# A change to a kernel

A Trainium2 kernel in Tile for eight cores. Each change is traced through the code before it is run; then its result is given, and at the end why.

## The reference

~~~python
import math
import jax, jax.numpy as jnp
from jax import lax
import numpy as np
D_MODEL = 1024
BATCH = 1
SEQ = 1024
DEPTH = 1
MEM_LEN = 256
CONV_CH = D_MODEL
CONV_K = 31
DIFF_HEADS = D_MODEL // 128
DIFF_HEAD_DIM = 64
DIFF_V_DIM = 2 * DIFF_HEAD_DIM
DIFF_WIDTH = DIFF_HEADS * DIFF_V_DIM
X_HEADS = 4
X_HEAD_DIM = D_MODEL // X_HEADS
X_WIDTH = X_HEADS * X_HEAD_DIM
N_BRANCH = 3
Q_BLOCK = 128
IN_SIZES = (
    2 * CONV_CH,
    CONV_CH,
    DIFF_WIDTH,
    DIFF_WIDTH,
    DIFF_WIDTH,
    DIFF_WIDTH,
    X_WIDTH,
    X_WIDTH,
    N_BRANCH * D_MODEL,
)
IN_COLS = sum(IN_SIZES)
IN_SPLITS = tuple(int(c) for c in np.cumsum(IN_SIZES)[:-1])
kernel_name = "hybrid_conformer_diffattn_memxattn_gated"
def rms_norm(x, g, eps=1e-6):
    xf = x.astype(jnp.float32)
    y = xf * lax.rsqrt(jnp.mean(xf * xf, axis=-1, keepdims=True) + eps)
    return (y * g.astype(jnp.float32)).astype(x.dtype)
def layer_norm(x, g, b, eps=1e-5):
    xf = x.astype(jnp.float32)
    mu = jnp.mean(xf, axis=-1, keepdims=True)
    xc = xf - mu
    y = xc * lax.rsqrt(jnp.mean(xc * xc, axis=-1, keepdims=True) + eps)
    return (y * g.astype(jnp.float32) + b.astype(jnp.float32)).astype(x.dtype)
def alibi_slopes(n_heads):
    return 2.0 ** (-8.0 * jnp.arange(1, n_heads + 1, dtype=jnp.float32) / n_heads)
def lambda_init_for(layer_idx):
    return 0.8 - 0.6 * math.exp(-0.3 * layer_idx)
def conformer_conv_branch(a_glu, gate, dw, dw_b, ln_g, ln_b, w_proj):
    a, b = jnp.split(a_glu, 2, axis=-1)
    u = a * jax.nn.sigmoid(b)
    u = lax.conv_general_dilated(
        u, dw[:, None, :], window_strides=(1,), padding=[(CONV_K - 1, 0)],
        dimension_numbers=("NWC", "WIO", "NWC"), feature_group_count=CONV_CH) + dw_b
    u = layer_norm(u, ln_g, ln_b)
    u = jax.nn.silu(u) * jax.nn.silu(gate)
    return u @ w_proj
def differential_attention_branch(q, k, v, gate, qn_g, kn_g, lq1, lk1, lq2, lk2,
                                  subln_g, w_proj, lambda_init):
    B, S = q.shape[0], q.shape[1]
    H, d = DIFF_HEADS, DIFF_HEAD_DIM
    nb = S // Q_BLOCK
    q = rms_norm(q.reshape(B, S, H, 2, d), qn_g)
    k = rms_norm(k.reshape(B, S, H, 2, d), kn_g)
    kt = k.transpose(0, 2, 3, 1, 4)
    vt = v.reshape(B, S, H, DIFF_V_DIM).transpose(0, 2, 1, 3)
    qb = q.reshape(B, nb, Q_BLOCK, H, 2, d).transpose(1, 0, 3, 4, 2, 5)
    lam = (jnp.exp(jnp.sum(lq1.astype(jnp.float32) * lk1.astype(jnp.float32)))
           - jnp.exp(jnp.sum(lq2.astype(jnp.float32) * lk2.astype(jnp.float32)))
           + lambda_init)
    slopes = alibi_slopes(H)
    scale = DIFF_HEAD_DIM ** -0.5
    kpos = jnp.arange(S)
    def one_block(args):
        qblk, t0 = args
        tpos = t0 + jnp.arange(Q_BLOCK)
        dist = (tpos[:, None] - kpos[None, :]).astype(jnp.float32)
        bias = -slopes[:, None, None] * dist
        s = jnp.einsum("bhmqd,bhmkd->bhmqk", qblk, kt).astype(jnp.float32) * scale
        s = s + bias[None, :, None]
        s = jnp.where(dist >= 0, s, -jnp.inf)
        p = jax.nn.softmax(s, axis=-1)
        a = (p[:, :, 0] - lam * p[:, :, 1]).astype(vt.dtype)
        return jnp.einsum("bhqk,bhkd->bhqd", a, vt)
    o = lax.map(one_block, (qb, jnp.arange(nb) * Q_BLOCK))
    o = o.transpose(1, 0, 3, 2, 4).reshape(B, S, H, DIFF_V_DIM)
    o = rms_norm(o, subln_g) * (1.0 - lambda_init)
    o = o.reshape(B, S, DIFF_WIDTH) * jax.nn.silu(gate)
    return o @ w_proj
def memory_cross_attention_branch(q, gate, mem_h, w_mem_kv, qn_g, kn_g, w_proj):
    B, S = q.shape[0], q.shape[1]
    M = mem_h.shape[1]
    k, v = jnp.split(mem_h @ w_mem_kv, 2, axis=-1)
    q = rms_norm(q.reshape(B, S, X_HEADS, X_HEAD_DIM), qn_g)
    k = rms_norm(k.reshape(B, M, X_HEADS, X_HEAD_DIM), kn_g)
    v = v.reshape(B, M, X_HEADS, X_HEAD_DIM)
    s = jnp.einsum("bshd,bmhd->bhsm", q, k).astype(jnp.float32) * (X_HEAD_DIM ** -0.5)
    p = jax.nn.softmax(s, axis=-1).astype(v.dtype)
    o = jnp.einsum("bhsm,bmhd->bshd", p, v).reshape(B, S, X_WIDTH) * jax.nn.silu(gate)
    return o @ w_proj
def setup_float32(seed: int = 0) -> dict:
    key = jax.random.key(0)
    ks = jax.random.split(key, 24)
    f32 = jnp.float32
    L, D = DEPTH, D_MODEL
    def nrm(k, shape, scale):
        return jax.random.normal(k, shape, f32) * scale
    def gain(k, shape):
        return 1.0 + 0.05 * jax.random.normal(k, shape, f32)
    return {
        "x": jax.random.normal(ks[0], (BATCH, SEQ, D), f32),
        "mem": jax.random.normal(ks[1], (BATCH, MEM_LEN, D), f32),
        "norm_g": gain(ks[2], (L, D)),
        "mem_norm_g": gain(ks[3], (L, D)),
        "w_in": nrm(ks[4], (L, D, IN_COLS), D ** -0.5),
        "conv_dw": nrm(ks[5], (L, CONV_K, CONV_CH), CONV_K ** -0.5),
        "conv_dw_b": nrm(ks[6], (L, CONV_CH), 0.02),
        "conv_ln_g": gain(ks[7], (L, CONV_CH)),
        "conv_ln_b": nrm(ks[8], (L, CONV_CH), 0.02),
        "w_conv_proj": nrm(ks[9], (L, CONV_CH, D), CONV_CH ** -0.5),
        "diff_qn_g": gain(ks[10], (L, DIFF_HEAD_DIM)),
        "diff_kn_g": gain(ks[11], (L, DIFF_HEAD_DIM)),
        "lambda_q1": nrm(ks[12], (L, DIFF_HEAD_DIM), 0.1),
        "lambda_k1": nrm(ks[13], (L, DIFF_HEAD_DIM), 0.1),
        "lambda_q2": nrm(ks[14], (L, DIFF_HEAD_DIM), 0.1),
        "lambda_k2": nrm(ks[15], (L, DIFF_HEAD_DIM), 0.1),
        "diff_subln_g": gain(ks[16], (L, DIFF_V_DIM)),
        "w_diff_proj": nrm(ks[17], (L, DIFF_WIDTH, D), DIFF_WIDTH ** -0.5),
        "w_mem_kv": nrm(ks[18], (L, D, 2 * X_WIDTH), D ** -0.5),
        "x_qn_g": gain(ks[19], (L, X_HEAD_DIM)),
        "x_kn_g": gain(ks[20], (L, X_HEAD_DIM)),
        "w_x_proj": nrm(ks[21], (L, X_WIDTH, D), X_WIDTH ** -0.5),
        "w_out": nrm(ks[22], (L, D, D), D ** -0.5),
    }
def reference_float32(x, mem, norm_g, mem_norm_g, w_in, conv_dw, conv_dw_b, conv_ln_g, conv_ln_b,
              w_conv_proj, diff_qn_g, diff_kn_g, lambda_q1, lambda_k1, lambda_q2, lambda_k2,
              diff_subln_g, w_diff_proj, w_mem_kv, x_qn_g, x_kn_g, w_x_proj, w_out):
    B, S, D = x.shape
    for l in range(DEPTH):
        h = rms_norm(x, norm_g[l])
        mem_h = rms_norm(mem, mem_norm_g[l])
        (c_glu, c_gate, d_q, d_k, d_v, d_gate, x_q, x_gate, merge) = jnp.split(
            h @ w_in[l], IN_SPLITS, axis=-1)
        y_conv = conformer_conv_branch(c_glu, c_gate, conv_dw[l], conv_dw_b[l],
                                       conv_ln_g[l], conv_ln_b[l], w_conv_proj[l])
        y_diff = differential_attention_branch(
            d_q, d_k, d_v, d_gate, diff_qn_g[l], diff_kn_g[l], lambda_q1[l], lambda_k1[l],
            lambda_q2[l], lambda_k2[l], diff_subln_g[l], w_diff_proj[l], lambda_init_for(l))
        y_mem = memory_cross_attention_branch(x_q, x_gate, mem_h, w_mem_kv[l],
                                              x_qn_g[l], x_kn_g[l], w_x_proj[l])
        g = jax.nn.sigmoid(merge.reshape(B, S, N_BRANCH, D))
        y = g[:, :, 0] * y_conv + g[:, :, 1] * y_diff + g[:, :, 2] * y_mem
        x = x + y @ w_out[l]
    return x
_drawn_inputs = setup_float32
def setup_float32(seed=0):
    import zlib
    import numpy as np
    out = dict(_drawn_inputs(seed))
    spreads = {}
    factors = {'mem_norm_g': 8.0,
     'conv_dw_b': 7.5,
     'conv_ln_g': 15.86,
     'conv_ln_b': 41.654,
     'diff_qn_g': 4.55,
     'diff_kn_g': 4.884,
     'lambda_q1': 3.276,
     'lambda_q2': 200.0,
     'diff_subln_g': 13.503,
     'x_qn_g': 8.0,
     'x_kn_g': 8.0}
    for name, (base, spread) in spreads.items():
        noise = np.random.default_rng([zlib.crc32(name.encode()), seed]).standard_normal(out[name].shape)
        drawn = base * np.exp(spread * noise) if base else spread * noise
        out[name] = __import__('jax').numpy.asarray(drawn.astype(out[name].dtype))
    for name, factor in factors.items():
        out[name] = (out[name] * factor).astype(out[name].dtype)
    return out
def setup_inputs():
    return {k: jnp.asarray(v).astype(jnp.bfloat16) for k, v in setup_float32(0).items()}
def reference(**inputs):
    out = reference_float32(**{k: v.astype(jnp.float32) for k, v in inputs.items()})
    return jax.tree.map(lambda v: v.astype(jnp.bfloat16), out)
~~~

## The kernel

This version passes the check below.

~~~python
import numpy as np
import concourse.bass as bass
from concourse import mybir
BF = mybir.dt.bfloat16
F32 = mybir.dt.float32
H16 = mybir.dt.float16
AF = mybir.ActivationFunctionType
OP = mybir.AluOpType
AX = mybir.AxisListType
G8 = ("core_a", "core_b", "hbm")
GROUPS = [list(range(8))]
SET_N = "natural_log_exp_and_others"
SET_S = "silu_and_others"
def input_shard_spec():
    return {
        "conv_dw": (None, None, G8),
        "conv_dw_b": (None, G8),
    }
def kernel(tc, ins, outs):
    nc = tc.nc
    out = outs[0]
    ds = bass.ds
    slopes = nc.inline_tensor(
        np.repeat((2.0 ** -np.arange(1, 9)).astype(np.float32)[:, None], 128, 1), name="slopes"
    )
    with (
        tc.sbuf_pool(name="persist", bufs=1) as P,
        tc.sbuf_pool(name="work", bufs=2) as W,
        tc.psum_pool(name="psum", bufs=1) as PS,
        tc.manual_schedule(),
    ):
        def mm(dt=F32):
            return PS.tile([128, 512] if dt == F32 else [128, 1024], dt, name="mm", tag="mm", bufs=3)
        def big(dt=F32):
            return PS.tile([128, 1024] if dt == F32 else [128, 2048], dt, name="s", tag="s", bufs=2)
        pid = nc.sync.partition_id()
        hoff = (pid // 2) * 256
        c128 = pid * 128
        pe_half = nc.tensor.partition_id() % 2
        hT = P.tile([128, 2, 8, 8, 64], H16, name="hT", tag="hT")
        cin = P.tile([128, 8, 2, 128], BF, name="cin")
        xin = P.tile([128, 8, 2, 64], BF, name="xin")
        din = P.tile([128, 8, 128], BF, name="din")
        xo = P.tile([128, 1024], BF, name="xo")
        xrows = ins["x"][0].rearrange("(h t) f -> h t f", h=2)
        for h in range(2):
            nc.sync.dma_start(out=xo[64 * h:64 * h + 64], in_=xrows[h, ds(pid * 64, 64)])
        memn = P.tile([128, 2, 1024], BF, name="memn", tag="e4", bufs=2)
        nc.sync.dma_start(out=memn[:], in_=ins["mem"][0].rearrange("(b p) f -> p b f", p=128))
        win = ins["w_in"][0].rearrange("(k p) c -> p k c", p=128)
        wkv = ins["w_mem_kv"][0].rearrange("(k p) c -> p k c", p=128)
        def load_w(name, src, width=128):
            t = P.tile([128, 8, width], BF, name=name, tag=f"w{width}", bufs=7 if width == 128 else 4)
            nc.sync.dma_start(out=t[:], in_=src)
            return t
        wxk = load_w("wxk", wkv[:, :, ds(hoff, 256)], 256)
        wxv = load_w("wxv", wkv[:, :, ds(1024 + hoff, 256)], 256)
        wb = load_w("wb", win[:, :, ds(1024 + c128, 128)])
        slope = P.tile([128, 1], F32, name="slope")
        nc.sync.dma_start(out=slope[:], in_=slopes[ds(pid, 1), :].rearrange("a p -> p a"))
        ident = P.tile([128, 128], BF, name="ident")
        nc.gpsimd.memset(ident[:], 1.0)
        nc.gpsimd.affine_select(out=ident[:], in_=ident[:], compare_op=OP.is_equal, fill=0.0, base=0,
                                pattern=[[-1, 128]], channel_multiplier=1)
        idh = P.tile([128, 128], H16, name="idh")
        nc.gpsimd.tensor_copy(idh[:], ident[:])
        eps6 = P.tile([128, 1], F32, name="eps6")
        nc.gpsimd.memset(eps6[:], 1e-6)
        eps5 = P.tile([128, 1], F32, name="eps5")
        nc.gpsimd.memset(eps5[:], 1e-5)
        vec = P.tile([128, 72], F32, name="vec")
        cols = {}
        def col(key):
            return vec[:, cols[key][0]:cols[key][0] + cols[key][1]]
        def vrows(specs, base):
            n = sum(k for _, _, k, _ in specs)
            t = P.tile([n, 128], BF, name=f"vr{base}")
            r0 = 0
            for eng, key, k, srcs in specs:
                w = 128 // len(srcs)
                for j, src in enumerate(srcs):
                    eng.dma_start(out=t[r0:r0 + k, w * j:w * j + w], in_=src)
                cols[key] = (base + r0, k)
                r0 += k
            return t, n
        def vk(key):
            return [ins[key][0].rearrange("(k p) -> k p", p=128)]
        vrA, nA = vrows([(nc.scalar, "norm_g", 8, vk("norm_g")), (nc.scalar, "mem_norm_g", 8, vk("mem_norm_g")),
                         (nc.scalar, "x_kn_g", 2, vk("x_kn_g"))], 0)
        nc.scalar.preload_act_table_set(SET_N)
        vrB, nB = vrows([(nc.scalar, "conv_dw", 31, [ins["conv_dw"][0]]), (nc.scalar, "conv_dw_b", 1, vk("conv_dw_b")),
                         (nc.gpsimd, "conv_ln_g", 8, vk("conv_ln_g")), (nc.gpsimd, "conv_ln_b", 8, vk("conv_ln_b")),
                         (nc.gpsimd, "x_qn_g", 2, vk("x_qn_g")), (nc.gpsimd, "diff_subln_g", 1, vk("diff_subln_g")),
                         (nc.gpsimd, "diff_qn_g", 1, [ins["diff_qn_g"][:]] * 2),
                         (nc.gpsimd, "diff_kn_g", 1, [ins["diff_kn_g"][:]] * 2)], nA)
        o256 = P.tile([128, 128], BF, name="o256")
        nc.gpsimd.memset(o256[:], 1.0 / 256)
        ng, mg, xkg = col("norm_g"), col("mem_norm_g"), col("x_kn_g")
        def rstd(dst, src, scale, eps):
            nc.scalar.activation(dst, src, AF.Ln, bias=eps[:], scale=scale)
            nc.scalar.activation(dst, dst, AF.Exp, scale=-0.5)
        with tc.collective(
            replica_groups=GROUPS,
            shared_outs=[hT[:], cin[:], xin[:], din[:]],
            sems=6,
            stream="main",
        ) as cc:
            sems = list(cc.sems)
            def bcast(dst, src, cc=cc, sems=sems, **pat):
                s = sems.pop(0)
                inc = cc.remote_dma_broadcast_einops(dst, src, remote_sem=s, **pat)
                cc.wait_inc(s, inc, acquire=[dst])
            pv = mm(BF)
            nc.tensor.transpose(pv[:, 0:nA], vrA[:], ident[0:nA, 0:nA])
            nc.vector.tensor_copy(vec[:, 0:nA], pv[:, 0:nA])
            junk = P.tile([128, 1024], BF, name="junk", tag="vn")
            ss = P.tile([128, 1], F32, name="ss")
            xh = P.tile([128, 1024], H16, name="xh", tag="xh")
            hs = P.tile([128, 2, 8, 64], H16, name="hs")
            nc.vector.tensor_tensor_reduce(junk[:], xo[:], xo[:], 1.0, 0.0, OP.mult, OP.add, ss[:])
            rstd(ss[:], ss[:], 1.0 / 1024, eps6)
            nc.vector.tensor_scalar(xh[:], xo[:], ss[:], None, OP.mult)
            ph = mm(H16)
            for k in range(8):
                nc.tensor.transpose(ph[:, k * 128:(k + 1) * 128], xh[:, k * 128:(k + 1) * 128], idh[:])
            phv = ph[:].rearrange("p (k h t) -> p k h t", k=8, h=2)
            for h in range(2):
                nc.vector.tensor_tensor(hs[:, h], phv[:, :, h], ng.unsqueeze(2).broadcast_to([128, 8, 64]), OP.mult)
                bcast(hT[:, h], hs[:, h], repeat="R p k t -> S p R k t")
            hown = P.tile([128, 8, 2, 64], H16, name="hown")
            for h in range(2):
                nc.gpsimd.tensor_copy(hown[:, :, h], hs[:, h])
            hown = hown[:].rearrange("p k h t -> p k (h t)")
            wa = P.tile([128, 8, 128], BF, name="wa", tag="w128", bufs=7)
            nc.vector.memset(wa[:, 0, 0:1], 0.0)
            nc.sync.dma_start(out=wa[:], in_=win[:, :, ds(c128, 128)])
            wcg = load_w("wcg", win[:, :, ds(2048 + c128, 128)])
            wdg = load_w("wdg", win[:, :, ds(6144 + c128, 128)])
            wxg = load_w("wxg", win[:, :, ds(8192 + hoff, 256)], 256)
            wq = load_w("wq", win[:, :, ds(3072 + c128, 128)])
            wk = load_w("wk", win[:, :, ds(4096 + c128, 128)])
            wv = load_w("wv", win[:, :, ds(5120 + c128, 128)])
            wxq = load_w("wxq", win[:, :, ds(7168 + hoff, 256)], 256)
            def load_big(src, n, tag="wbig", bufs=6):
                t = P.tile([128, 8, 512], BF, name="wbig", tag=tag, bufs=bufs)
                nc.sync.dma_start(out=t[:], in_=src[:, :, n * 512:(n + 1) * 512])
                return t
            wm = [[load_big(win[:, :, 9216 + 1024 * i:10240 + 1024 * i], n) for n in range(2)] for i in range(3)]
            wov = ins["w_out"][0].rearrange("(k p) c -> p k c", p=128)
            wp = {}
            for key in ("w_x_proj", "w_conv_proj"):
                for n in range(2):
                    wp[key, n] = load_big(ins[key][0].rearrange("(k p) c -> p k c", p=128), n)
            wo = [load_w(f"wo{n}", wov[:, :, n * 256:(n + 1) * 256], 256) for n in range(4)]
            mh = P.tile([128, 2, 1024], H16, name="mh", tag="e4", bufs=2)
            mT = P.tile([128, 8, 256], H16, name="mT", tag="e4", bufs=2)
            mss = P.tile([128, 2], F32, name="mss")
            junk2 = P.tile([128, 1024], BF, name="junk2", tag="kT")
            for b in range(2):
                nc.scalar.activation(junk2[:], memn[:, b], AF.Square, accum_out=mss[:, b:b + 1])
            rstd(mss[:], mss[:], 1.0 / 1024, eps6)
            pm = big(H16)
            for b in range(2):
                nc.vector.tensor_scalar(mh[:, b], memn[:, b], mss[:, b:b + 1], None, OP.mult)
            for k in range(8):
                for b in range(2):
                    nc.tensor.transpose(pm[:, k * 256 + b * 128:k * 256 + (b + 1) * 128],
                                        mh[:, b, k * 128:(k + 1) * 128], idh[:])
            for k in range(8):
                src = pm[:, k * 256:(k + 1) * 256]
                if k % 2:
                    nc.vector.tensor_scalar(mT[:, k], src, mg[:, k:k + 1], None, OP.mult)
                else:
                    nc.scalar.activation(mT[:, k], src, AF.Copy, scale=mg[:, k:k + 1])
            def norm256(pss, n, gcol, dst):
                pn = mm()
                for d in range(2):
                    sq = W.tile([128, 512], BF, name="sq")
                    nc.scalar.activation(sq[:, :n], pss[d], AF.Square)
                    nc.tensor.matmul(pn[:, :n], lhsT=o256[:], rhs=sq[:, :n], start=d == 0, stop=d == 1)
                rr = W.tile([128, 512], F32, name="rr")
                rstd(rr[:, :n], pn[:, :n], 1.0, eps6)
                for d in range(2):
                    nc.vector.scalar_tensor_tensor(dst[:, d], pss[d], gcol[:, d:d + 1], rr[:, :n], OP.mult, OP.mult)
            xkT = P.tile([128, 2, 256], H16, name="xkT")
            xvn = P.tile([128, 2, 256], BF, name="xvn")
            xkr = W.tile([128, 512], F32, name="xkr", tag="sb")
            def mem_k():
                pk = mm()
                for d in range(2):
                    for k in range(8):
                        nc.tensor.matmul(pk[:, d * 256:(d + 1) * 256], lhsT=wxk[:, k, d * 128:(d + 1) * 128],
                                         rhs=mT[:, k], start=k == 0, stop=k == 7)
                nc.vector.tensor_copy(xkr[:], pk[:])
            def mem_v():
                pvv = mm()
                for b in range(2):
                    for k in range(8):
                        nc.tensor.matmul(pvv[:, b * 256:(b + 1) * 256], lhsT=mT[:, k, b * 128:(b + 1) * 128],
                                         rhs=wxv[:, k], start=k == 0, stop=k == 7)
                nc.vector.tensor_copy(xvn[:].rearrange("p a b -> p (a b)"), pvv[:])
            pv2 = mm(BF)
            nc.tensor.transpose(pv2[:, 0:nB], vrB[:], ident[0:nB, 0:nB])
            nc.vector.tensor_copy(vec[:, nA:nA + nB], pv2[:, 0:nB])
            cb, lng, lnb, kg = col("conv_dw_b"), col("conv_ln_g"), col("conv_ln_b"), col("diff_kn_g")
            xqg = P.tile([128, 2], F32, name="xqg")
            sg, qg = P.tile([128, 1], F32, name="sg"), P.tile([128, 1], F32, name="qg")
            dwb = P.tile([128, 31], F32, name="dwb")
            cb2 = P.tile([128, 2], F32, name="cb2")
            for rr_ in range(2):
                for cc_ in range(2):
                    nc.vector.tensor_copy(cb2[64 * cc_:64 * cc_ + 64, rr_:rr_ + 1], cb[64 * rr_:64 * rr_ + 64, :])
            nc.vector.tensor_scalar(dwb[:], col("conv_dw"), 0.5, None, OP.mult)
            nc.vector.tensor_scalar(qg[:], col("diff_qn_g"), -0.125, None, OP.mult)
            nc.vector.tensor_scalar(xqg[:], col("x_qn_g"), 1.0 / 16, None, OP.mult)
            nc.vector.tensor_scalar(sg[:], col("diff_subln_g"), 0.8, None, OP.mult)
            u = P.tile([128, 30 + 1024], BF, name="u")
            nc.gpsimd.memset(u[:, 0:30], 0.0)
            bo = P.tile([128, 128], BF, name="bo")
            nc.gpsimd.memset(bo[:], 0.0)
            nc.gpsimd.memset(bo[0:64, 0:64], 1.0 / 64)
            nc.gpsimd.memset(bo[64:128, 64:128], 1.0 / 64)
            o128 = P.tile([128, 128], BF, name="o128")
            nc.gpsimd.memset(o128[:], 1.0 / 128)
            o1k = P.tile([128, 128], BF, name="o1k")
            nc.gpsimd.memset(o1k[:], 1.0 / 1024)
            qz = P.tile([128, 2, 1024], H16, name="qz", tag="qz")
            nc.gpsimd.memset(qz[64:128, 0], 0.0)
            nc.gpsimd.memset(qz[0:64, 1], 0.0)
            lam4 = P.tile([128, 4, 64], BF, name="lam4")
            for i, nm in enumerate(("lambda_q1", "lambda_k1", "lambda_q2", "lambda_k2")):
                nc.gpsimd.dma_start(out=lam4[:, i], in_=ins[nm][0].partition_broadcast(128))
            diagw = P.tile([128, 32, 128], BF, name="diagw", tag="diagw")
            for k in range(31):
                nc.gpsimd.tensor_scalar(diagw[:, k], ident[:], dwb[:, k:k + 1], 1.0, OP.mult, OP.mult)
            biasT = P.tile([128, 1024], F32, name="biasT")
            nc.gpsimd.iota(biasT[:], pattern=[[-1, 1024]], base=896, channel_multiplier=1,
                           allow_small_or_imprecise_dtypes=True)
            nc.gpsimd.tensor_scalar(biasT[:], biasT[:], slope[:], 0.0, OP.mult, OP.add)
            nc.gpsimd.affine_select(out=biasT[:], in_=biasT[:], compare_op=OP.is_ge, fill=1e30, base=896,
                                    pattern=[[-1, 1024]], channel_multiplier=1)
            for n in range(2):
                wp["w_diff_proj", n] = load_big(ins["w_diff_proj"][0].rearrange("(k p) c -> p k c", p=128), n,
                                                *((("diagw", 1),) if n == 0 else ((),))[0])
            def proj(w, h, ps):
                for k in range(8):
                    nc.tensor.matmul(ps, lhsT=w[:, k], rhs=hT[:, h, :, k, :], start=k == 0, stop=k == 7)
                return ps
            nc.scalar.preload_act_table_set(SET_S)
            cpk = P.tile([128, 8, 2, 128], BF, name="cpk")
            cpv = cpk[:].rearrange("p s c (h t) -> p s c h t", h=2)
            dgs = P.tile([128, 1024], BF, name="dgs")
            xgs = P.tile([128, 2, 512], BF, name="xgs")
            ths = []
            for h in range(2):
                ps = proj(wb, h, mm()[:])
                th = W.tile([128, 512], BF, name="th", tag="g", bufs=2)
                nc.scalar.activation(th[:], ps, AF.Tanh, scale=0.5)
                ths.append(th)
                (mem_k, mem_v)[h]()
            for h in range(2):
                ps = proj(wa, h, mm()[:])
                nc.vector.scalar_tensor_tensor(u[:, 30 + h * 512:30 + (h + 1) * 512], ths[h][:], 1.0, ps, OP.add, OP.mult)
            for h in range(2):
                ps = proj(wcg, h, mm()[:])
                nc.scalar.activation(cpv[:, :, 1, h, :], ps.rearrange("p (s t) -> p s t", s=8), AF.Silu)
            for h in range(2):
                ps = proj(wdg, h, mm()[:])
                nc.scalar.activation(dgs[:, h * 512:(h + 1) * 512], ps, AF.Silu)
            def xproj(w, d, ps, k0=0, k1=8):
                for k in range(k0, k1):
                    nc.tensor.matmul(ps, lhsT=w[:, k, d * 128:(d + 1) * 128],
                                     rhs=hT[:, ds(pe_half, 1), :, k, :].rearrange("p a r t -> p (a r) t"),
                                     start=k == 0, stop=k == 7)
                return ps
            for d in range(2):
                ps = xproj(wxg, d, mm()[:])
                nc.scalar.activation(xgs[:, d], ps, AF.Silu)
            nc.scalar.preload_act_table_set(SET_N)
            pc = [big() for _ in range(2)]
            for k in range(31):
                for hc in range(2):
                    for ht in range(2):
                        ch, tp = slice(64 * hc, 64 * hc + 64), slice(64 * ht, 64 * ht + 64)
                        nc.tensor.matmul(pc[hc][tp, 0:512], lhsT=diagw[ch, k, ch],
                                         rhs=u[ch, ht * 512 + k:ht * 512 + k + 512],
                                         start=k == 0, stop=k == 30)
            for hc in range(2):
                for ht in range(2):
                    ch, tp = slice(64 * hc, 64 * hc + 64), slice(64 * ht, 64 * ht + 64)
                    src = pc[hc][tp, 0:512].rearrange("p (s t) -> p s t", s=8)
                    if hc == 0:
                        nc.scalar.activation(cpv[ch, :, 0, ht, :], src, AF.Identity, bias=cb2[tp, hc:hc + 1])
                    else:
                        nc.vector.tensor_scalar(cpv[ch, :, 0, ht, :], src, cb2[tp, hc:hc + 1], None, OP.add)
            bcast(cin[:], cpk[:], rearrange="R p S c t -> S p R c t")
            lj = P.tile([128, 64], F32, name="lj")
            ld = P.tile([128, 2], F32, name="ld")
            for i in range(2):
                nc.vector.tensor_tensor_reduce(lj[:], lam4[:, 2 * i], lam4[:, 2 * i + 1], 1.0, 0.0, OP.mult, OP.add,
                                               ld[:, i:i + 1])
            nc.scalar.activation(ld[:], ld[:], AF.Exp)
            nlam = P.tile([128, 1], F32, name="nlam")
            nc.vector.tensor_tensor(nlam[:], ld[:, 1:2], ld[:, 0:1], OP.subtract)
            nc.vector.tensor_scalar(nlam[:], nlam[:], -0.2, None, OP.add)
            kT = P.tile([128, 1024], H16, name="kT", tag="kT")
            vn = P.tile([128, 8, 128], BF, name="vn", tag="vn")
            sqs = {}
            def qk_a(w, h, ps):
                proj(w, h, ps)
                sq = W.tile([128, 512], BF, name="sq")
                nc.scalar.activation(sq[:], ps, AF.Square)
                return sq
            def qk_b(isq, h, ps, sq):
                sl = slice(h * 512, (h + 1) * 512)
                pn = PS.tile([128, 512], F32, name="po", tag="po", bufs=1)
                nc.tensor.matmul(pn[:], lhsT=bo[:], rhs=sq[:], start=True, stop=True)
                rr = W.tile([128, 512], F32, name="rr")
                rstd(rr[:], pn[:], 1.0, eps6)
                if isq:
                    for m in range(2):
                        p = slice(64 * m, 64 * m + 64)
                        nc.vector.scalar_tensor_tensor(qz[p, m, sl], ps[p, :], qg[p, :], rr[p, :], OP.mult, OP.mult)
                else:
                    nc.vector.scalar_tensor_tensor(kT[:, sl], ps, kg, rr[:], OP.mult, OP.mult)
            def v_a(hv):
                ps = proj(wv, hv, mm()[:])
                vt = W.tile([128, 512], BF, name="sq")
                nc.scalar.activation(vt[:], ps, AF.Copy)
                return vt
            def v_b(hv, vt):
                pt = mm(BF)
                for b in range(4):
                    nc.tensor.transpose(pt[:, b * 128:(b + 1) * 128], vt[:, b * 128:(b + 1) * 128], ident[:])
                nc.vector.tensor_copy(vn[:, 4 * hv:4 * hv + 4].rearrange("p a b -> p (a b)"), pt[:, 0:512])
            todo = [(wq, True, 0, lambda: big()[:, 0:512]), (wk, False, 0, lambda: big()[:, 0:512]),
                    (wq, True, 1, lambda: mm()[:]), (wk, False, 1, lambda: mm()[:])]
            prev = None
            for w, isq, h, alloc in todo:
                ps = alloc()
                sq = qk_a(w, h, ps)
                if prev:
                    qk_b(*prev)
                prev = (isq, h, ps, sq)
            vt0 = v_a(0)
            qk_b(*prev)
            vt1 = v_a(1)
            v_b(0, vt0)
            xqT = P.tile([128, 2, 512], H16, name="xqT")
            xqp = {}
            def xq_part(d):
                xqp[d] = xproj(wxq, d, mm()[:])
                if d == 1:
                    norm256([xqp[0], xqp[1]], 512, xqg, xqT)
            xact = P.tile([128, 8, 2, 64], BF, name="xact")
            pT = P.tile([128, 2, 512], BF, name="pT", tag="pT")
            mst = {}
            def mem_S(b2):
                ps = mm()
                mx = W.tile([128, 2], F32, name="mx")
                l = W.tile([128, 2], F32, name="l")
                r = W.tile([128, 2], F32, name="r")
                pe = W.tile([128, 2, 256], BF, name="pe")
                pd = W.tile([128, 2, 128], BF, name="pd")
                for bb in range(2):
                    b = 2 * b2 + bb
                    for d in range(2):
                        nc.tensor.matmul(ps[:, bb * 256:(bb + 1) * 256], lhsT=xqT[:, d, b * 128:(b + 1) * 128],
                                         rhs=xkT[:, d], start=d == 0, stop=d == 1)
                nc.vector.tensor_reduce(mx[:], ps[:].rearrange("p (a b) -> p a b", a=2), AX.X, OP.max, negate=True)
                for bb in range(2):
                    nc.scalar.activation(pe[:, bb], ps[:, bb * 256:(bb + 1) * 256], AF.Exp,
                                         bias=mx[:, bb:bb + 1], accum_out=l[:, bb:bb + 1])
                nc.vector.reciprocal(r[:], l[:])
                for bb in range(2):
                    nc.vector.tensor_scalar(pd[:, bb], ident[:], r[:, bb:bb + 1], None, OP.mult)
                mst[b2] = (pe, pd)
            def mem_P(b2):
                pe, pd = mst[b2]
                pt = mm()
                for bb in range(2):
                    for kb in range(2):
                        nc.tensor.matmul(pt[:, kb * 256 + bb * 128:kb * 256 + (bb + 1) * 128],
                                         lhsT=pe[:, bb, kb * 128:(kb + 1) * 128], rhs=pd[:, bb],
                                         start=True, stop=True)
                nc.scalar.activation(pT[:, :, b2 * 256:(b2 + 1) * 256],
                                     pt[:].rearrange("p (a b) -> p a b", a=2), AF.Copy)
            def mem_V():
                for d in range(2):
                    ps = mm()
                    for kb in range(2):
                        nc.tensor.matmul(ps[:], lhsT=xvn[:, kb, d * 128:(d + 1) * 128], rhs=pT[:, kb],
                                         start=kb == 0, stop=kb == 1)
                    nc.vector.tensor_tensor(xact[:, :, d, :], ps[:].rearrange("p (s t) -> p s t", s=8),
                                            xgs[:, d].rearrange("p (s t) -> p s t", s=8), OP.mult)
                bcast(xin[:], xact[:], rearrange="R p S d t -> S p R d t")
                x_gather()
            mraw = P.tile([128, 3, 1024], BF, name="mraw")
            mps = {}
            def merge(i, n, part, on_act):
                if part == 0:
                    mps[i, n] = mm()
                ps = mps[i, n]
                for k in range(4 * part, 4 * part + 4):
                    nc.tensor.matmul(ps[:], lhsT=hown[:, k], rhs=wm[i][n][:, k], start=k == 0, stop=k == 7)
                if part == 0:
                    return
                dst = mraw[:, i, n * 512:(n + 1) * 512]
                if on_act:
                    nc.scalar.activation(dst, ps[:], AF.Copy)
                else:
                    nc.vector.tensor_copy(dst, ps[:])
            c1 = P.tile([128, 8, 128], F32, name="c1", tag="e4", bufs=2)
            cq = P.tile([128, 8, 128], BF, name="cq", tag="xh")
            lst = P.tile([128, 3, 128], F32, name="lst")
            def ln_a():
                nc.scalar.activation(cq[:], cin[:, :, 0], AF.Square)
            def ln_b():
                ps = mm()
                for r in range(8):
                    nc.tensor.matmul(ps[:, 0:128], lhsT=o1k[:], rhs=cin[:, r, 0], start=r == 0, stop=r == 7)
                for r in range(8):
                    nc.tensor.matmul(ps[:, 128:256], lhsT=o1k[:], rhs=cq[:, r], start=r == 0, stop=r == 7)
                nc.vector.tensor_copy(lst[:, 0], ps[:, 0:128])
                nc.vector.tensor_tensor(lst[:, 1], lst[:, 0], lst[:, 0], OP.mult)
                nc.vector.tensor_tensor(lst[:, 1], ps[:, 128:256], lst[:, 1], OP.subtract)
                nc.vector.tensor_scalar(lst[:, 1], lst[:, 1], 0.0, None, OP.max)
                rstd(lst[:, 1], lst[:, 1], 1.0, eps5)
                g = nc.gpsimd
                g.tensor_tensor(c1[:], cin[:, :, 0], lst[:, 0:1].broadcast_to([128, 8, 128]), OP.subtract)
                g.tensor_tensor(c1[:], c1[:], lst[:, 1:2].broadcast_to([128, 8, 128]), OP.mult)
                g.tensor_tensor(c1[:], c1[:], lng.unsqueeze(2).broadcast_to([128, 8, 128]), OP.mult)
                g.tensor_tensor(c1[:], c1[:], lnb.unsqueeze(2).broadcast_to([128, 8, 128]), OP.add)
            dact = P.tile([128, 8, 2, 64], BF, name="dact")
            ops_ = [None]
            st = {}
            def att_S(i):
                nk = 128 * (i + 1)
                pss = []
                for m in range(2):
                    ps = big()
                    for c in range(0, nk, 512):
                        n = min(512, nk - c)
                        nc.tensor.matmul(ps[:, c:c + n], lhsT=qz[:, m, i * 128:(i + 1) * 128], rhs=kT[:, c:c + n],
                                         start=True, stop=True)
                    pss.append(ps)
                st[i] = [pss]
            def att_X(i):
                nk = 128 * (i + 1)
                mn = W.tile([128, 2], F32, name="mn")
                l = W.tile([128, 2], F32, name="al")
                pm = []
                for m in range(2):
                    ps = st[i][0][m]
                    sb = W.tile([128, 1024], F32, name="sb", tag="sb")
                    nc.vector.tensor_tensor_reduce(sb[:, :nk], ps[:, :nk], biasT[:, 1024 - nk:], 1.0, 3e38,
                                                   OP.add, OP.min, mn[:, m:m + 1])
                    pb = W.tile([128, 1024], BF, name=f"pb{m}")
                    nc.scalar.activation(pb[:, :nk], sb[:, :nk], AF.Exp, scale=-1.0, bias=mn[:, m:m + 1],
                                         accum_out=l[:, m:m + 1])
                    pm.append(pb)
                st[i] = [pm, l]
            def att_B(i):
                nk = 128 * (i + 1)
                pm, l = st[i]
                r = W.tile([128, 2], F32, name="ar")
                nc.vector.reciprocal(r[:], l[:])
                nc.vector.tensor_tensor(r[:, 1:2], r[:, 1:2], nlam[:], OP.mult)
                a = W.tile([128, 1024], BF, name="t2")
                nc.vector.tensor_scalar(a[:, :nk], pm[1][:, :nk], r[:, 1:2], None, OP.mult)
                nc.vector.scalar_tensor_tensor(a[:, :nk], pm[0][:, :nk], r[:, 0:1], a[:, :nk], OP.mult, OP.add)
                st[i].append(a)
            def att_C(i):
                a = st[i][2]
                pt = mm(BF)
                for j in range(i + 1):
                    nc.tensor.transpose(pt[:, j * 128:(j + 1) * 128], a[:, j * 128:(j + 1) * 128], ident[:])
                aT = W.tile([128, 8, 128], BF, name="aT")
                nc.scalar.activation(aT[:, :i + 1], pt[:, :128 * (i + 1)].rearrange("p (j q) -> p j q", q=128), AF.Copy)
                st[i].append(aT)
            def att_D(i):
                aT = st[i][3]
                if i % 4 == 0:
                    ops_[0] = PS.tile([128, 512], F32, name="po", tag="po", bufs=1)
                po = ops_[0]
                for j in range(i + 1):
                    nc.tensor.matmul(po[:, (i % 4) * 128:(i % 4 + 1) * 128], lhsT=vn[:, j], rhs=aT[:, j],
                                     start=j == 0, stop=j == i)
            def att_N(h):
                sl = slice(h * 512, (h + 1) * 512)
                po = ops_[0]
                sq = W.tile([128, 512], BF, name="sq")
                nc.scalar.activation(sq[:], po[:], AF.Square)
                pn = mm()
                nc.tensor.matmul(pn[:], lhsT=o128[:], rhs=sq[:], start=True, stop=True)
                rr = W.tile([128, 512], F32, name="rr")
                rstd(rr[:], pn[:], 1.0, eps6)
                oT = W.tile([128, 512], BF, name="oT", tag="g", bufs=2)
                nc.vector.scalar_tensor_tensor(oT[:], po[:], sg[:], rr[:], OP.mult, OP.mult)
                nc.vector.tensor_tensor(dact[:, :, h, :], oT[:].rearrange("p (s t) -> p s t", s=8),
                                        dgs[:, sl].rearrange("p (s t) -> p s t", s=8), OP.mult)
                if h == 1:
                    bcast(din[:], dact[:].rearrange("p s h t -> p s (h t)"), rearrange="R p S t -> S p R t")
            cact = P.tile([128, 8, 128], BF, name="cact")
            xiv = P.tile([128, 8, 128], BF, name="xiv", tag="pT")
            acts = {"w_conv_proj": cact, "w_x_proj": xiv, "w_diff_proj": din}
            pps = {}
            def x_gather():
                for h in range(2):
                    nc.gpsimd.tensor_copy(
                        xiv[:].rearrange("p (j d) (h t) -> p j d h t", d=2, h=2)[:, :, :, h],
                        xin[:].rearrange("p (j h) d t -> p j h d t", h=2)[:, :, h])
            def pproj(key, n):
                ps = big()[:, 0:512] if key == "w_x_proj" else mm()[:]
                for k in range(8):
                    nc.tensor.matmul(ps, lhsT=acts[key][:, k], rhs=wp[key, n][:, k], start=k == 0, stop=k == 7)
                pps[key, n] = ps
            L = lambda f, *a: (lambda: f(*a))
            v_b(1, vt1)
            norm256([xkr[:, 0:256], xkr[:, 256:512]], 256, xkg, xkT)
            def merge_q(i, n, on_act):
                return [L(merge, i, n, part, on_act) for part in range(2)]
            queue = [L(xq_part, 0), L(xq_part, 1)]
            queue += merge_q(0, 0, True) + [L(mem_S, 0)] + merge_q(0, 1, False) + [L(mem_S, 1), ln_a, ln_b]
            queue += merge_q(1, 0, True) + [L(mem_P, 0), L(mem_P, 1)] + merge_q(1, 1, False) + [mem_V]
            queue += merge_q(2, 0, True) + merge_q(2, 1, False)
            budget = [(2, 0), (1, 1), (2, 1), (1, 1), (2, 1), (2, 1), (2, 1), (2, 1), (0, 0)]
            def take(n):
                for _ in range(n):
                    if queue:
                        queue.pop(0)()
            for i in range(9):
                if i < 8:
                    att_S(i)
                if i > 0:
                    att_B(i - 1)
                if i < 8:
                    att_X(i)
                take(budget[i][0])
                if i > 0:
                    att_C(i - 1)
                take(budget[i][1])
                if i > 0:
                    att_D(i - 1)
                if i == 4:
                    att_N(0)
            att_N(1)
            take(len(queue))
            pproj("w_x_proj", 0)
            pproj("w_x_proj", 1)
            nc.scalar.preload_act_table_set(SET_S)
            nc.scalar.activation(c1[:], c1[:], AF.Silu)
            nc.vector.tensor_tensor(cact[:], c1[:], cin[:, :, 1], OP.mult)
            for i in (2, 0, 1):
                nc.scalar.activation(mraw[:, i], mraw[:, i], AF.Tanh, scale=0.5)
            ya = P.tile([128, 2, 512], F32, name="ya", tag="e4", bufs=2)
            yt = W.tile([128, 2, 512], F32, name="yt", tag="sb")
            yb = P.tile([128, 1024], BF, name="yb", tag="kT")
            def combine(key, mi, n):
                sl = slice(n * 512, (n + 1) * 512)
                first = key == "w_x_proj"
                dst = ya[:, n] if first else yt[:, n]
                nc.vector.scalar_tensor_tensor(dst, mraw[:, mi, sl], 1.0, pps[key, n], OP.add, OP.mult)
                if key == "w_conv_proj":
                    nc.vector.tensor_tensor(ya[:, n], ya[:, n], yt[:, n], OP.add)
                elif key == "w_diff_proj":
                    nc.vector.tensor_tensor(yb[:, sl], ya[:, n], yt[:, n], OP.add)
            for key, mi in (("w_x_proj", 2), ("w_conv_proj", 0), ("w_diff_proj", 1)):
                for n in range(2):
                    if key != "w_x_proj":
                        pproj(key, n)
                    combine(key, mi, n)
        yT = P.tile([128, 8, 128], BF, name="yT", tag="qz")
        for n in range(2):
            pt = mm(BF)
            for j in range(4):
                k = 4 * n + j
                nc.tensor.transpose(pt[:, j * 128:(j + 1) * 128], yb[:, k * 128:(k + 1) * 128], ident[:])
            nc.scalar.activation(yT[:, 4 * n:4 * n + 4], pt[:, 0:512].rearrange("p (j q) -> p j q", q=128), AF.Copy)
        oact = P.tile([128, 4, 256], BF, name="oact", tag="vn")
        oall = P.tile([128, 4, 8, 256], BF, name="oall", tag="hT")
        outv = out[0].rearrange("(h r t) f -> h t r f", h=2, r=8)
        with tc.collective(replica_groups=GROUPS, shared_outs=[oall[:]], sems=4, stream="outs") as cc2:
            sems2 = list(cc2.sems)
            for n in range(4):
                ps = mm()
                for k in range(8):
                    nc.tensor.matmul(ps[:, 0:256], lhsT=yT[:, k], rhs=wo[n][:, k], start=k == 0, stop=k == 7)
                nc.vector.scalar_tensor_tensor(oact[:, n], ps[:, 0:256], 0.5, xo[:, n * 256:(n + 1) * 256],
                                               OP.mult, OP.add)
                bcast(oall[:, n], oact[:, n], cc2, sems2, repeat="R p f -> S p R f")
                for h in range(2):
                    nc.sync.dma_start(out=outv[h, :, :, n * 256:(n + 1) * 256], in_=oall[64 * h:64 * h + 64, n])
~~~

## The check

Each version is built for the chip and then run in the instruction-level simulator with its race detector on. The run must end, and the outputs must be finite and agree with the reference within bounds. A version can fail by a data race, a semaphore race, a deadlock, NaN or inf, wrong values, a read of memory that it has not written, or a refusal by the build. The simulator fills memory that was never written with NaN and refuses most reads of bytes that still belong to an earlier tile. Tile gives a tile its slot at its first write; tiles of one tag take their slots in the order in which the code first writes them, while other ready work may be reordered; a deadlock over slots is found when the kernel is built.

## Change 1, to the kernel above

~~~diff
--- before.py
+++ after.py
@@ -116,7 +116,7 @@
             junk = P.tile([128, 1024], BF, name="junk", tag="vn")
             ss = P.tile([128, 1], F32, name="ss")
             xh = P.tile([128, 1024], H16, name="xh", tag="xh")
-            hs = P.tile([128, 2, 8, 64], H16, name="hs")
+            hs = P.tile([128, 2, 8, 64], H16, name="hs", tag="hs")
             nc.vector.tensor_tensor_reduce(junk[:], xo[:], xo[:], 1.0, 0.0, OP.mult, OP.add, ss[:])
             rstd(ss[:], ss[:], 1.0 / 1024, eps6)
             nc.vector.tensor_scalar(xh[:], xo[:], ss[:], None, OP.mult)
@@ -346,13 +346,13 @@
             qk_b(*prev)
             vt1 = v_a(1)
             v_b(0, vt0)
-            xqT = P.tile([128, 2, 512], H16, name="xqT")
+            xqT = P.tile([128, 2, 512], H16, name="xqT", tag="xqT")
             xqp = {}
             def xq_part(d):
                 xqp[d] = xproj(wxq, d, mm()[:])
                 if d == 1:
                     norm256([xqp[0], xqp[1]], 512, xqg, xqT)
-            xact = P.tile([128, 8, 2, 64], BF, name="xact")
+            xact = P.tile([128, 8, 2, 64], BF, name="xact", tag="hs")
             pT = P.tile([128, 2, 512], BF, name="pT", tag="pT")
             mst = {}
             def mem_S(b2):
@@ -501,7 +501,7 @@
                                         dgs[:, sl].rearrange("p (s t) -> p s t", s=8), OP.mult)
                 if h == 1:
                     bcast(din[:], dact[:].rearrange("p s h t -> p s (h t)"), rearrange="R p S t -> S p R t")
-            cact = P.tile([128, 8, 128], BF, name="cact")
+            cact = P.tile([128, 8, 128], BF, name="cact", tag="xqT")
             xiv = P.tile([128, 8, 128], BF, name="xiv", tag="pT")
             acts = {"w_conv_proj": cact, "w_x_proj": xiv, "w_diff_proj": din}
             pps = {}
@@ -510,66 +510,81 @@
                     nc.gpsimd.tensor_copy(
                         xiv[:].rearrange("p (j d) (h t) -> p j d h t", d=2, h=2)[:, :, :, h],
                         xin[:].rearrange("p (j h) d t -> p j h d t", h=2)[:, :, h])
-            def pproj(key, n):
-                ps = big()[:, 0:512] if key == "w_x_proj" else mm()[:]
-                for k in range(8):
-                    nc.tensor.matmul(ps, lhsT=acts[key][:, k], rhs=wp[key, n][:, k], start=k == 0, stop=k == 7)
-                pps[key, n] = ps
+            ya = P.tile([128, 2, 512], F32, name="ya", tag="e4", bufs=2)
+            yt = P.tile([128, 2, 512], F32, name="yt", tag="yt")
+            def pproj(key, n, part):
+                if part == 0:
+                    pps[key, n] = mm()
+                ps = pps[key, n]
+                for k in range(4 * part, 4 * part + 4):
+                    nc.tensor.matmul(ps[:], lhsT=acts[key][:, k], rhs=wp[key, n][:, k], start=k == 0, stop=k == 7)
+                if part == 1 and key != "w_diff_proj":
+                    nc.vector.tensor_copy((ya if key == "w_x_proj" else yt)[:, n], ps[:])
+            def conv_act():
+                nc.scalar.activation(yt[:].rearrange("p a b -> p (a b)"), c1[:].rearrange("p a b -> p (a b)"),
+                                     AF.Exp, scale=-1.0)
+                e = yt[:].rearrange("p a b -> p (a b)")
+                nc.gpsimd.tensor_tensor(c1[:], c1[:], cin[:, :, 1], OP.mult)
+                nc.vector.tensor_scalar(e, e, 1.0, None, OP.add)
+                nc.vector.reciprocal(e, e)
+                nc.vector.tensor_tensor(cact[:].rearrange("p a b -> p (a b)"), e,
+                                        c1[:].rearrange("p a b -> p (a b)"), OP.mult)
             L = lambda f, *a: (lambda: f(*a))
             v_b(1, vt1)
             norm256([xkr[:, 0:256], xkr[:, 256:512]], 256, xkg, xkT)
             def merge_q(i, n, on_act):
                 return [L(merge, i, n, part, on_act) for part in range(2)]
-            queue = [L(xq_part, 0), L(xq_part, 1)]
-            queue += merge_q(0, 0, True) + [L(mem_S, 0)] + merge_q(0, 1, False) + [L(mem_S, 1), ln_a, ln_b]
-            queue += merge_q(1, 0, True) + [L(mem_P, 0), L(mem_P, 1)] + merge_q(1, 1, False) + [mem_V]
-            queue += merge_q(2, 0, True) + merge_q(2, 1, False)
-            budget = [(2, 0), (1, 1), (2, 1), (1, 1), (2, 1), (2, 1), (2, 1), (2, 1), (0, 0)]
-            def take(n):
-                for _ in range(n):
-                    if queue:
-                        queue.pop(0)()
-            for i in range(9):
+            xq_part(0)
+            fill = {
+                (0, 0): [L(xq_part, 1)],
+                (1, 0): merge_q(0, 0, True), (1, 1): [L(mem_S, 0)],
+                (2, 0): merge_q(0, 1, True)[:1], (2, 1): [L(mem_S, 1)] + merge_q(0, 1, True)[1:],
+                (3, 0): merge_q(1, 0, True)[:1] + [L(mem_P, 0)],
+                (3, 1): merge_q(1, 0, True)[1:] + [L(mem_P, 1), ln_a],
+                (4, 0): merge_q(1, 1, True)[:1] + [mem_V], (4, 1): [ln_b] + merge_q(1, 1, True)[1:],
+                (5, 0): merge_q(2, 0, True)[:1], (5, 1): merge_q(2, 0, True)[1:],
+                (6, 0): merge_q(2, 1, True)[:1] + [conv_act], (6, 1): merge_q(2, 1, True)[1:],
+                (7, 0): [L(pproj, "w_x_proj", 0, 0)], (7, 1): [L(pproj, "w_x_proj", 0, 1)],
+                (8, 0): [L(pproj, "w_x_proj", 1, 0)], (8, 1): [L(pproj, "w_x_proj", 1, 1)],
+                (9, 0): [L(pproj, "w_conv_proj", 0, 0)], (9, 1): [],
+            }
+            for i in range(10):
                 if i < 8:
                     att_S(i)
-                if i > 0:
-                    att_B(i - 1)
+                if i > 1:
+                    att_C(i - 2)
                 if i < 8:
                     att_X(i)
-                take(budget[i][0])
-                if i > 0:
-                    att_C(i - 1)
-                take(budget[i][1])
-                if i > 0:
-                    att_D(i - 1)
-                if i == 4:
+                for f in fill.get((i, 0), []):
+                    f()
+                if i > 1:
+                    att_D(i - 2)
+                if i == 5:
                     att_N(0)
+                if 0 < i < 9:
+                    att_B(i - 1)
+                for f in fill.get((i, 1), []):
+                    f()
             att_N(1)
-            take(len(queue))
-            pproj("w_x_proj", 0)
-            pproj("w_x_proj", 1)
+            pproj("w_conv_proj", 0, 1)
+            pproj("w_conv_proj", 1, 0)
+            pproj("w_conv_proj", 1, 1)
             nc.scalar.preload_act_table_set(SET_S)
-            nc.scalar.activation(c1[:], c1[:], AF.Silu)
-            nc.vector.tensor_tensor(cact[:], c1[:], cin[:, :, 1], OP.mult)
             for i in (2, 0, 1):
                 nc.scalar.activation(mraw[:, i], mraw[:, i], AF.Tanh, scale=0.5)
-            ya = P.tile([128, 2, 512], F32, name="ya", tag="e4", bufs=2)
-            yt = W.tile([128, 2, 512], F32, name="yt", tag="sb")
             yb = P.tile([128, 1024], BF, name="yb", tag="kT")
-            def combine(key, mi, n):
+            yd = W.tile([128, 2, 512], F32, name="yd", tag="sb")
+            for n in range(2):
                 sl = slice(n * 512, (n + 1) * 512)
-                first = key == "w_x_proj"
-                dst = ya[:, n] if first else yt[:, n]
-                nc.vector.scalar_tensor_tensor(dst, mraw[:, mi, sl], 1.0, pps[key, n], OP.add, OP.mult)
-                if key == "w_conv_proj":
-                    nc.vector.tensor_tensor(ya[:, n], ya[:, n], yt[:, n], OP.add)
-                elif key == "w_diff_proj":
-                    nc.vector.tensor_tensor(yb[:, sl], ya[:, n], yt[:, n], OP.add)
-            for key, mi in (("w_x_proj", 2), ("w_conv_proj", 0), ("w_diff_proj", 1)):
-                for n in range(2):
-                    if key != "w_x_proj":
-                        pproj(key, n)
-                    combine(key, mi, n)
+                nc.vector.scalar_tensor_tensor(ya[:, n], mraw[:, 2, sl], 1.0, ya[:, n], OP.add, OP.mult)
+                nc.vector.scalar_tensor_tensor(yt[:, n], mraw[:, 0, sl], 1.0, yt[:, n], OP.add, OP.mult)
+                nc.gpsimd.tensor_tensor(ya[:, n], ya[:, n], yt[:, n], OP.add)
+            for n in range(2):
+                sl = slice(n * 512, (n + 1) * 512)
+                pproj("w_diff_proj", n, 0)
+                pproj("w_diff_proj", n, 1)
+                nc.vector.scalar_tensor_tensor(yd[:, n], mraw[:, 1, sl], 1.0, pps["w_diff_proj", n][:], OP.add, OP.mult)
+                nc.vector.tensor_tensor(yb[:, sl], ya[:, n], yd[:, n], OP.add)
         yT = P.tile([128, 8, 128], BF, name="yT", tag="qz")
         for n in range(2):
             pt = mm(BF)
~~~

### Trace

1. The diff, hunk by hunk.
- `hs` gets tag `"hs"`.
- `xqT` gets its own tag; `xact` joins tag `"hs"`.
- `cact` joins tag `"xqT"`.
- `ya` (tag `e4`) and `yt` (now pool `P`, own tag) move up. `pproj` is split in halves, uses `mm()` and evacuates to `ya` or `yt`. `conv_act` replaces the Silu with Exp, add, reciprocal and product.
- The queue becomes the table `fill`. The attention loop runs 10 trips, with C and D two trips behind S.
- The tail has `yd` in tag `sb`, in-place combines, and a Pool add.

2. Does `xact` overwrite `hs` while it is in use? Both are 2 × 8 × 64 × 2 = 2048 bytes. `hs` is read by `bcast(hT[:, h], hs[:, h], ...)` and by `nc.gpsimd.tensor_copy(hown[:, :, h], hs[:, h])`. `xact` is first written in `mem_V`, slot (4, 0), long after both in program order. A release depends on all accessors, so the write waits for the sends and the two copies. Neither of those waits for `xact`, so there is no cycle.

3. `cact` in `xqT`'s slot: 8 × 128 × 2 = 2048 bytes, equal to 2 × 512 × 2. `xqT` is written in `xq_part(1)` at (0, 0) and last read by `mem_S(1)` at (2, 1). `cact` is first written at (6, 0). Closed by that ordering.

4. Tag `e4`, two slots, first writes in order: `memn`, `mh`, `mT`, `c1`, `ya`. `c1` takes `mh`'s slot and `ya` takes `mT`'s. `ya` is first written at (7, 1); `mT` was last read by `mem_k` and `mem_v`. `c1` keeps its slot through `conv_act`. No wait points backward.

5. Space: the old `yt` lived in `sb`, so the new `yt` adds 4096 bytes. `xact` and `cact` losing their own slots gives back 2048 + 2048. `yd` reuses `sb` at 4096 bytes, the same width as `sb`. Net growth is zero.

6. Loop by hand.
- i = 0: S(0), X(0), `xq_part(1)`.
- i = 1: S(1), X(1), two halves of merge (0,0), B(0), `mem_S(0)`.
- i = 2: S(2), C(0), X(2), half merge, D(0), B(1), `mem_S(1)`, other half.
- i = 5: S(5), C(3), X(5), half merge, D(3), `att_N(0)`, B(4), other half.
- i = 9: C(7), half of `w_conv_proj`, D(7), then `att_N(1)`.

C(i) always follows B(i) by one trip, so `st[i][2]` exists. D follows C in the same trip, so `st[i][3]` exists.

7. Are two work buffers enough for the deeper pipeline? At trip i, X(i) writes `pb0`, `pb1` and `al` while those of i−1 are live: two. X(i+1) needs the slot of i−1, and B(i−1) came at the end of trip i. `t2`: C(i−2) reads its tile before B(i−1) writes another. `aT` lives within one trip. All fit.

8. PSUM: 3 `mm` + 2 × 2 `s` + 1 `po` = 8 banks. An open half merge holds one `mm`. In trip 4 it holds one while `mem_V` takes two in turn and `ln_b` takes one; none of those waits for the second half. At i = 9 the half `w_conv_proj` holds one while `att_N(1)` needs one. At the start, `xq_part(0)`, `xq_part(1)` and `pn` take three, and `norm256` frees them. No cycle.

9. `po`: D(0) allocates it, D(3) at i = 5 ends it, and `att_N(0)` reads it in that trip. D(4) at i = 6 allocates again. Each group starts after the previous group in the bank has stopped, in disjoint columns, so clearing bits harms no open sum.

10. Weights: merges still run 00, 01, 10, 11, 20, 21, the order in which `wbig` slots are passed on. x uses come next, then conv, then diff. The queued loads keep draining.

11. Broadcasts: `hT` twice, `cin`, `xin`, `din`, five of six semaphores, same order. `x_gather` now precedes `ln_b` on Pool, but sending `xact` needs nothing from `ln_b`, so cores do not wait in a ring.

12. `yt` serves twice. `conv_act` writes it by Exp, then adds 1, takes reciprocals, and multiplies into `cact`. `nc.vector.tensor_copy((ya if key == "w_x_proj" else yt)[:, n], ps[:])` overwrites it only after matmuls that read `cact`. The Pool product overwrites `c1` after Exp read it; the tracked dependency orders them. The algebra is c1·gate/(1+e^(−c1)), right for silu times the gated half.

13. Tables: `conv_act` uses Exp while `SET_N` is active, and the merges use Copy. Tanh follows the `SET_S` preload. Pool touches only SBUF operands. Each DVE instruction has at most one PSUM tensor.

14. Range of the new Exp: can `AF.Exp, scale=-1.0` on unclamped `c1` overflow? `c1` is the layer-norm result times `lng` plus `lnb`. `'conv_ln_g': 15.86` makes the gain about 15.86 ± 0.8, and `lnb` has deviation 0.83. The Exp input reaches the fp32 limit at about 88.7, so a normalised value near −5.6 suffices. There are 1024 × 1024 values.

15. How likely is −5.6? Each channel's deviation follows its own 31 taps of random `conv_dw`, spreading about 13 percent across channels; the gain adds 5 percent. Combined scale deviation is about 0.137. The largest contribution comes from channels near 1.35 times the mean, where the tail is about 4.1 sigma. The integral gives about 1.2e-6 per element, roughly one element expected; the heavier tail of a·sigmoid(b) raises this to two or three. An infinity in `yt` is therefore likely, though not certain.

16. What follows from it? The Trainium skill's ScalarE page gives special results for exp, +Inf→+Inf among them, and a high saturation beyond the threshold; it gives no clamp that keeps it finite. Adding 1 leaves inf, the reciprocal gives 0, and 0 times a finite `c1` is 0, close to the true silu. The output itself stays finite. The removed `AF.Silu` had no such intermediate.

17. Tail: `ya` and `yt` are combined with `mraw` rows 2 and 0, the Pool add follows, then `yd` with row 1. The missing halves are restored by 0.5 at the output and in `dwb`. Values agree.

18. Weighing: slots, banks, order and operands close. The one open place is step 14: `yt` probably takes an infinity between Exp and reciprocal. If non-finite intermediates are rejected, that is met first; if only outputs count, the reciprocal closes it. The printed lines do not settle which. The forecast leans to a non-finite value on the way, with a pass nearly as likely.

Verdict before the run: it produces NaN or inf (chance of passing: 46 in 100).

### Result

The version produced NaN or inf.

~~~text
concourse.bass_interp.WorkerFailure: Worker process crashed during simulation: 3 (exit code 1), 5 (exit code 1)
Worker 3 raised bass_rust.NonfiniteError: dt.float32@c1_732_set:[[1024, 128], [1, 1024]]_acted has 1 nonfinite elements, 0.000762939453125%
(The other workers' errors are in this exception's `raised`, and on stderr.)
~~~

## Trying a fix

Step 14 found it: worker 3's message shows one nonfinite element in the activated `c1_732` view, 128 × 1024, in the `AF.Exp` of `conv_act`; worker 5's text is left out. The repair must bound `c1` below before Exp; a floor of -80 leaves silu practically zero.

~~~diff
--- before.py
+++ after.py
@@ -522,4 +522,5 @@
                     nc.vector.tensor_copy((ya if key == "w_x_proj" else yt)[:, n], ps[:])
             def conv_act():
+                nc.vector.tensor_scalar(c1[:], c1[:], -80.0, None, OP.max)
                 nc.scalar.activation(yt[:].rearrange("p a b -> p (a b)"), c1[:].rearrange("p a b -> p (a b)"),
                                      AF.Exp, scale=-1.0)
~~~

With `c1` at least -80, Exp gives at most about 5.5e34, so the add stays finite and the reciprocal, about 1.8e-35, is a normal fp32 number. The later readers of `c1` wait for the tracked in-place write. No tile or bank is added, and clamped elements contribute practically nothing either way. The remaining risk is a fault in the tail that the early stop hid; steps 9 to 11 and 17 speak against one. Chance of passing: 90 in 100.

The patched version passed the check.

The pass confirms that the floor at -80 removes the infinity; that the tail hides no second fault was borne out too. It was not run on a chip. The patch cures the fault and adds one Vector pass over `c1` between `ln_b` and Exp. "The repair must bound `c1`" is too strong: only Exp's input needs the bound. The last `OP.add` of `ln_b` is another place to mend.

## Why change 1 failed

The rule comes from the message: a non-finite result of an activation ends the run, even where the output would be finite. The first kernel held `AF.Silu` on `c1`, which forms no e^(−`c1`) in a tile. On a chip the output would, by the code's arithmetic, stay finite and right (not run), provided VectorE's reciprocal of inf is 0, so only the checker objects.

The trace in hindsight. The forecast was right, and for the real cause: step 14 decided it, with 88.7/15.86 ≈ 5.6 confirmed on recount, and the patched version passed.

Step 15 is false in detail: "near 1.35 times the mean" and "4.1 sigma". With its own deviation 0.137 the integrand peaks near 1.29, at about 4.3 sigma, and the integral is about 6e-7 rather than "1.2e-6", or about 0.6 element in 1024 × 1024. The conclusion, about one element or a few, survives; its heavier-tail correction was a guess.

Step 16's arithmetic on the later zero holds on paper, but its "it gives no clamp" reads the page too loosely: the Trainium skill's ScalarE page does say that out-of-range inputs are clamped to ±max, and the high saturation stands on the page about activation tables. The message, not the page, shows that this Exp gave a non-finite value. Step 18's doubt, whether this intermediate infinity counts, is settled: it does.

To carry over. When a built-in Silu is replaced by Exp, add and reciprocal, bound the Exp input from the printed gains and the number of elements against about 88.7, since this check rejects an infinity even where the reciprocal would turn it into 0.
